# A change to a kernel

A Trainium2 kernel in Tile. Each change is traced through the code before it is run; then its result is given, and at the end why.

## The reference

~~~python
import jax, jax.numpy as jnp
from jax import lax
import numpy as np
D_MODEL = 1024
BATCH = 1
SEQ = 1024
DEPTH = 1
D_MIX = D_MODEL
SB_HEAD_DIM = 64
SB_WIDTH = D_MIX // 2
SB_HEADS = SB_WIDTH // SB_HEAD_DIM
GDN_HEAD_DIM = 128
GDN_WIDTH = D_MIX - SB_WIDTH
GDN_HEADS = GDN_WIDTH // GDN_HEAD_DIM
CONV_WIDTH = 4
CHUNK = 64
BLOCK_Q = 128
EPS = 1e-6
IN_SPLITS = (SB_WIDTH, SB_WIDTH, SB_WIDTH, SB_WIDTH,
             GDN_WIDTH, GDN_WIDTH, GDN_WIDTH, GDN_WIDTH,
             GDN_HEADS, GDN_HEADS)
D_IN = sum(IN_SPLITS)
kernel_name = "hybrid_stickbreak_gated_deltanet_block"
def rmsnorm(x, w):
    x32 = x.astype(jnp.float32)
    y = x32 * lax.rsqrt(jnp.mean(x32 * x32, axis=-1, keepdims=True) + EPS)
    return (y * w.astype(jnp.float32)).astype(x.dtype)
def l2norm(x):
    x32 = x.astype(jnp.float32)
    return x32 * lax.rsqrt(jnp.sum(x32 * x32, axis=-1, keepdims=True) + EPS)
def causal_depthwise_conv(x, w):
    k_taps, t_len = w.shape[0], x.shape[1]
    xp = jnp.pad(x, ((0, 0), (k_taps - 1, 0), (0, 0)))
    out = xp[:, 0:t_len] * w[0]
    for i in range(1, k_taps):
        out = out + xp[:, i:i + t_len] * w[i]
    return out
def stick_breaking_attention(q, k, v):
    t_len, d = q.shape[2], q.shape[3]
    scale = float(1.0 / np.sqrt(d))
    outs = []
    for blk in range(t_len // BLOCK_Q):
        start, end = blk * BLOCK_Q, (blk + 1) * BLOCK_Q
        qb = q[:, :, start:end]
        kb, vb = k[:, :, :end], v[:, :, :end]
        z = jnp.einsum('bhqd,bhkd->bhqk', qb, kb).astype(jnp.float32) * scale
        t_idx = start + jnp.arange(BLOCK_Q)
        s_idx = jnp.arange(end)
        causal = s_idx[None, :] < t_idx[:, None]
        sp = jnp.where(causal, jax.nn.softplus(z), 0.0)
        tail = lax.cumsum(sp, axis=sp.ndim - 1, reverse=True) - sp
        attn = jnp.where(causal, jnp.exp(jax.nn.log_sigmoid(z) - tail), 0.0)
        outs.append(jnp.einsum('bhqk,bhkd->bhqd', attn.astype(v.dtype), vb))
    return jnp.concatenate(outs, axis=2)
def gated_delta_chunked(q, k, v, g, beta):
    out_dtype = v.dtype
    b, h, t_len, dk = q.shape
    dv = v.shape[-1]
    n_chunks = t_len // CHUNK
    q = q.astype(jnp.float32) * float(dk ** -0.5)
    k = k.astype(jnp.float32)
    v = v.astype(jnp.float32)
    resh = lambda a: a.reshape((b, h, n_chunks, CHUNK) + a.shape[3:])
    q, k, v, g, beta = resh(q), resh(k), resh(v), resh(g.astype(jnp.float32)), resh(beta.astype(jnp.float32))
    g = lax.cumsum(g, axis=g.ndim - 1)
    incl = jnp.tril(jnp.ones((CHUNK, CHUNK), dtype=bool))
    strict = jnp.tril(jnp.ones((CHUNK, CHUNK), dtype=bool), k=-1)
    decay = jnp.exp(jnp.where(incl, g[..., :, None] - g[..., None, :], -jnp.inf))
    k_beta = k * beta[..., None]
    v_beta = v * beta[..., None]
    a_mat = jnp.where(strict, jnp.einsum('bhnid,bhnjd->bhnij', k_beta, k) * decay, 0.0)
    eye = jnp.eye(CHUNK, dtype=jnp.float32)
    rhs = jnp.concatenate([v_beta, k_beta * jnp.exp(g)[..., None]], axis=-1)
    sol = lax.linalg.triangular_solve(a_mat + eye, rhs, left_side=True, lower=True,
                                      unit_diagonal=True)
    u, w = sol[..., :dv], sol[..., dv:]
    attn_intra = jnp.where(incl, jnp.einsum('bhnid,bhnjd->bhnij', q, k) * decay, 0.0)
    def step(state, inp):
        q_c, k_c, u_c, w_c, g_c, a_c = inp
        v_new = u_c - jnp.einsum('bhcd,bhde->bhce', w_c, state)
        o_c = jnp.einsum('bhcd,bhde->bhce', q_c * jnp.exp(g_c)[..., None], state) \
            + jnp.einsum('bhij,bhje->bhie', a_c, v_new)
        g_last = g_c[..., -1]
        state = state * jnp.exp(g_last)[..., None, None] + jnp.einsum(
            'bhcd,bhce->bhde', k_c * jnp.exp(g_last[..., None] - g_c)[..., None], v_new)
        return state, o_c
    mv = lambda a: jnp.moveaxis(a, 2, 0)
    state0 = jnp.zeros((b, h, dk, dv), dtype=jnp.float32)
    _, o = lax.scan(step, state0, (mv(q), mv(k), mv(u), mv(w), mv(g), mv(attn_intra)))
    o = jnp.moveaxis(o, 0, 2).reshape(b, h, t_len, dv)
    return o.astype(out_dtype)
def setup_inputs(seed: int = 0) -> dict:
    key = jax.random.key(seed)
    ks = jax.random.split(key, 10)
    f32 = jnp.float32
    x = jax.random.normal(ks[0], (BATCH, SEQ, D_MODEL), f32)
    norm1_w = 1.0 + 0.02 * jax.random.normal(ks[1], (DEPTH, D_MODEL), f32)
    w_in = jax.random.normal(ks[2], (DEPTH, D_MODEL, D_IN), f32) * D_MODEL ** -0.5
    sb_norm_w = 1.0 + 0.02 * jax.random.normal(ks[3], (DEPTH, SB_HEAD_DIM), f32)
    gdn_conv_w = jax.random.normal(ks[4], (DEPTH, CONV_WIDTH, 3 * GDN_WIDTH), f32) * CONV_WIDTH ** -0.5
    gdn_A_log = jnp.log(jax.random.uniform(ks[5], (DEPTH, GDN_HEADS), f32, 1.0, 16.0))
    dt = jnp.exp(jax.random.uniform(ks[6], (DEPTH, GDN_HEADS), f32, float(np.log(1e-3)), float(np.log(1e-1))))
    gdn_dt_bias = dt + jnp.log(-jnp.expm1(-dt))
    gdn_norm_w = 1.0 + 0.02 * jax.random.normal(ks[7], (DEPTH, GDN_HEAD_DIM), f32)
    w_out = jax.random.normal(ks[8], (DEPTH, D_MIX, D_MODEL), f32) * D_MIX ** -0.5
    final_norm_w = 1.0 + 0.02 * jax.random.normal(ks[9], (D_MODEL,), f32)
    return {"x": x, "norm1_w": norm1_w, "w_in": w_in, "sb_norm_w": sb_norm_w,
            "gdn_conv_w": gdn_conv_w, "gdn_A_log": gdn_A_log, "gdn_dt_bias": gdn_dt_bias,
            "gdn_norm_w": gdn_norm_w, "w_out": w_out, "final_norm_w": final_norm_w}
def reference(x, norm1_w, w_in, sb_norm_w, gdn_conv_w, gdn_A_log, gdn_dt_bias,
              gdn_norm_w, w_out, final_norm_w):
    b, t_len, _ = x.shape
    split_idx = [int(s) for s in np.cumsum(IN_SPLITS)[:-1]]
    to_heads = lambda a, n, d: a.reshape(b, t_len, n, d).transpose(0, 2, 1, 3)
    for layer in range(DEPTH):
        h = rmsnorm(x, norm1_w[layer])
        proj = jnp.einsum('btd,de->bte', h, w_in[layer])
        sb_q, sb_k, sb_v, sb_z, g_q, g_k, g_v, g_z, g_b, g_a = jnp.split(proj, split_idx, axis=-1)
        o_sb = stick_breaking_attention(to_heads(sb_q, SB_HEADS, SB_HEAD_DIM),
                                        to_heads(sb_k, SB_HEADS, SB_HEAD_DIM),
                                        to_heads(sb_v, SB_HEADS, SB_HEAD_DIM))
        o_sb = rmsnorm(o_sb.transpose(0, 2, 1, 3), sb_norm_w[layer]).reshape(b, t_len, SB_WIDTH)
        o_sb = o_sb * jax.nn.silu(sb_z)
        qkv = jax.nn.silu(causal_depthwise_conv(jnp.concatenate([g_q, g_k, g_v], axis=-1),
                                                gdn_conv_w[layer]))
        gq, gk, gv = jnp.split(qkv, 3, axis=-1)
        gq = l2norm(to_heads(gq, GDN_HEADS, GDN_HEAD_DIM)).astype(x.dtype)
        gk = l2norm(to_heads(gk, GDN_HEADS, GDN_HEAD_DIM)).astype(x.dtype)
        gv = to_heads(gv, GDN_HEADS, GDN_HEAD_DIM)
        beta = jax.nn.sigmoid(g_b.astype(jnp.float32)).transpose(0, 2, 1)
        decay = (-jnp.exp(gdn_A_log[layer].astype(jnp.float32))
                 * jax.nn.softplus(g_a.astype(jnp.float32) + gdn_dt_bias[layer].astype(jnp.float32)))
        decay = decay.transpose(0, 2, 1)
        o_gdn = gated_delta_chunked(gq, gk, gv, decay, beta)
        o_gdn = rmsnorm(o_gdn.transpose(0, 2, 1, 3), gdn_norm_w[layer]).reshape(b, t_len, GDN_WIDTH)
        o_gdn = o_gdn * jax.nn.silu(g_z)
        mixed = jnp.concatenate([o_sb, o_gdn], axis=-1)
        x = x + jnp.einsum('bte,ed->btd', mixed, w_out[layer])
    return rmsnorm(x, final_norm_w)
_drawn_inputs = setup_inputs
def setup_inputs(seed=0):
    import zlib
    import numpy as np
    out = dict(_drawn_inputs(seed))
    spreads = {}
    factors = {'norm1_w': 3.154, 'sb_norm_w': 6.45, 'gdn_norm_w': 7.69, 'final_norm_w': 2.846}
    for name, (base, spread) in spreads.items():
        noise = np.random.default_rng([zlib.crc32(name.encode()), seed]).standard_normal(out[name].shape)
        drawn = base * np.exp(spread * noise) if base else spread * noise
        out[name] = __import__('jax').numpy.asarray(drawn.astype(out[name].dtype))
    for name, factor in factors.items():
        out[name] = (out[name] * factor).astype(out[name].dtype)
    return out
~~~

## The kernel

This version passes the check below. Parts that the changes do not touch are left out, as marked.

~~~python
import heapq
from contextlib import ExitStack
import numpy as np
import concourse.bass as bass
import concourse.tile as tile
from concourse import mybir
from concourse.masks import make_identity
F32 = mybir.dt.float32
F32R = mybir.dt.float32r
I32 = mybir.dt.int32
AF = mybir.ActivationFunctionType
ALU = mybir.AluOpType
AX = mybir.AxisListType
P = 128
T = 1024
D = 1024
NB = T // P
NK = D // P
SBH = 8
# ... lines 20 to 26 stand in the diff
HOPS = {"A": 145, "G": 75, "P": 197, "V": 130, "S": 900}
TO_PE = 70
PORT = 60
def _rsqrt(V, pool, y, a, n, tag):
    u = pool.tile([P, n], F32, tag=tag, name=tag) if pool else tag
    V.tensor_scalar(y.bitcast(I32), a.bitcast(I32), -0.5, float(0x5F3759DF), ALU.mult, ALU.add)
    for _ in range(3):
        V.scalar_tensor_tensor(u, y, -0.5, y, ALU.mult, ALU.mult)
        V.tensor_tensor(u, u, a, ALU.mult)
        r = V.scalar_tensor_tensor(y, u, 1.5, y, ALU.add, ALU.mult)
    return r
def _rsqrt1(V, y, a, h, u):
    V.tensor_scalar(y.bitcast(I32), a.bitcast(I32), -0.5, float(0x5F3759DF), ALU.mult, ALU.add)
    V.tensor_scalar(h, a, -0.5, None, ALU.mult)
    for _ in range(3):
        V.scalar_tensor_tensor(u, y, h, y, ALU.mult, ALU.mult)
        V.scalar_tensor_tensor(y, u, 1.5, y, ALU.add, ALU.mult)
class Op:
    def __init__(self, eng, ins, cost, prio, seq, table):
        self.eng, self.ins, self.cost, self.prio, self.seq, self.table = eng, ins, cost, prio, seq, table
        self.waits, self.ready, self.end, self.users, self.followers, self.begun = 0, 0.0, None, [], [], False
        self.port = False
class Region:
    def __init__(self, shape, space, before):
        self.free = int(np.prod(shape[1:]))
        self.space = space
        n = 1 if space == bass.MemoryType.PSUM else 4 * self.free if space == "SB" else -(-self.free * shape[0] // 16)
        self.writer = np.full(n, -1, np.int64)
        self.mark = np.zeros(n, bool)
        self.reads, self.ops, self.before, self.prev, self.held = [], [], before, None, False
    def ids(self, ap):
# ... lines 58 to 61 left out
        if self.space == "SB":
            p0 = off // self.free
            first = np.arange(p0 // 32, (p0 + ap.ap[0][1] - 1) // 32 + 1) * self.free + off % self.free
            dims = [(s, n) for s, n in ap.ap[1:] if s]
        else:
            first = np.array([off])
            if dims and dims[-1][0] == 1 and dims[-1][1] % 16 == 0:
                dims[-1] = (16, dims[-1][1] // 16)
        for s, n in dims:
            first = np.add.outer(first, s * np.arange(n)).ravel()
# ... lines 72 to 74 left out
class Pool:
    def __init__(self, ck, pool, space="SB", before=()):
        self.ck, self.pool, self.space, self.before = ck, pool, space, list(before)
        self.slots, self.all, self.last = {}, [], {}
    def tile(self, shape, dtype, name, tag=None, bufs=1, turn=False):
        if tag is None:
            t = self.pool.tile(shape, dtype, name=name)
        else:
            t = self.pool.tile(shape, dtype, tag=tag, bufs=bufs, name=name)
        key = tag or name
        slots = self.slots.setdefault(key, [])
        before = list(self.before)
        if len(slots) == bufs:
            old = slots[0] if turn else next((r for r in slots if r.idle(self.ck.now)), slots[0])
            slots.remove(old)
            before += old.ops
        r = Region(shape, self.space, before)
        r.prev = self.last.get(key)
        self.last[key] = r
        slots.append(r)
        self.all.append(r)
        self.ck.regions[t.tensor.name] = r
        return t
    def room(self, tag, bufs):
        slots = self.slots.get(tag, ())
        return len(slots) < bufs or any(r.idle(self.ck.now) for r in slots)
    def ops(self):
        return [o for r in self.all for o in r.ops]
class Model:
    def __init__(self, engines):
        self.now, self.events, self.seq = 0.0, [], 0
        self.regions = {}
        self.heads = {e: [] for e in "VAGS"}
        self.busy = {e: False for e in "VAGS"}
        self.order = {e: [] for e in "VAGS"}
        self.pe, self.pe_busy, self.pe_began, self.table, self.dma = [], False, 0.0, None, 0.0
        self.prio, self.pe_rows = 0, 128
        self.held = {"V": 0.0, "G": 0.0}
        for e, real in engines.items():
            setattr(self, e, Recorder(self, e, real))
    def at(self, t, f, *args):
        self.seq += 1
        heapq.heappush(self.events, (t, self.seq, f, args))
    def hold(self, held, *tiles):
        for t in tiles:
            self.regions[t.tensor.name].held = held
    def advance(self):
        t, _, f, args = heapq.heappop(self.events)
# ... lines 123 to 206 left out
    def start(self, eng):
# ... lines 208 to 219 left out
        if op.port:
            wait = max(0.0, self.held["G" if eng == "V" else "V"] - self.now)
# ... lines 222 to 232 left out
    def pull(self):
        if self.pe and not self.pe_busy and not self.pe[0].waits:
# ... lines 235 to 237 left out
            at = max(self.now, op.ready, self.pe_began + op.load)
# ... lines 239 to 250 left out
class Recorder:
    def __init__(self, model, eng, real):
        self.model, self.eng, self.real = model, eng, real
# ... lines 254 to 270 left out
    if eng == "V" and name in ("tensor_scalar", "tensor_copy") and outs[0].space != bass.MemoryType.PSUM and outs[0].shape[-1] % 2 == 0:
# ... lines 272 to 308 left out
class Stream:
    def __init__(self, gen, prio, other):
        self.gen, self.prio, self.other = gen, prio, other
        self.waits, self.gate = [], None
    def ready(self, ck):
        if self.gate and not self.gate():
            return False
        return all(o.end is not None and o.end + HOPS[o.eng] + TO_PE <= ck.now for o in self.waits)
# ... lines 317 to 329 left out
        ck.prio = s.other
# ... lines 331 to 343 left out
def block(tc, xT_d, x_d, n1_d, wE_d, wC_d, conv_d, alog_d, dtb_d, mixw_d, wo_d, fnw_d, out_d):
    nc = tc.nc
    ck = Model({"V": nc.vector, "A": nc.scalar, "G": nc.gpsimd, "P": nc.tensor, "S": nc.sync})
    V, A, G, TE, S = ck.V, ck.A, ck.G, ck.P, ck.S
    with ExitStack() as top:
# ... lines 349 to 355 left out
        ps = open_pool("ps", bass.MemoryType.PSUM)
        def pst(tag, bufs):
            return ps.tile([P, 512], F32, tag=tag, bufs=bufs, name=tag)
        pp = lambda: pst("pp", 2)
        pc = lambda: pst("pc", 1)
        pz = lambda: pst("pz", 4)
        po = lambda: pst("po", 1)
        step = cst.tile([P, 512], F32, name="step")
# ... lines 364 to 392 left out
        pr = open_pool("pr", side="right")
# ... lines 394 to 397 left out
        s0 = open_pool("s0", ctx=s0_ctx)
        s1 = open_pool("s1", ctx=s1_ctx, side="right")
        class Columns:
            def __init__(self, e):
                self.e, self.raw, self.hl = e, [], []
            def load(self):
                ck.prio, prio = WEIGHTS, ck.prio
                for u in range(2):
                    r = pr.tile([P, 512], F32, tag="wer", bufs=2, name="wer")
                    S.dma_start(r, wE_d[self.e, :, u * 512:u * 512 + 512])
                    self.raw.append(r)
                ck.prio = prio
            def split(self):
                ck.prio, prio = WEIGHTS, ck.prio
                r = self.raw[len(self.hl)]
                h = pr.tile([P, 4, P], F32R, tag="weh", bufs=3, name="weh")
                l = pr.tile([P, 4, P], F32R, tag="wel", bufs=3, name="wel")
                hf = h.rearrange("p k e -> p (k e)")
                A.activation(hf, r, AF.Copy)
                G.tensor_tensor(l.rearrange("p k e -> p (k e)"), r, hf.bitcast(F32), ALU.subtract)
                self.hl.append((h, l))
                ck.prio = prio
        def mm3(out, lh, ll, rh, rl, start, stop):
            TE.matmul(out, lh, rh, start=start, stop=False)
            TE.matmul(out, lh, rl, start=False, stop=False)
            TE.matmul(out, ll, rh, start=False, stop=stop)
        sm = at_.tile([P, 384], F32, tag="sg2", name="sm")
        ones, triu = [at_.tile([P, P * n], F32, tag=f"sg{n - 1}", name="one")[:, 0:P] for n in (1, 2)]
# ... lines 426 to 431 stand in the diff
            n = 3 - len(tags)
            t = [at_.tile([P, n, 512], F32R, tag=tag, bufs=bufs, name="xt") for tag, bufs in tags]
            return t[0][:, 0, :], t[-1][:, n - 1, :]
        rows = (("v2a", 2), ("cc", 2), ("cc", 2), ("sg7", 1))
        xt = {"1": [sums([t]) for t in (("kh", 1), ("kl", 1), ("q2", 1), ("v2a", 2))],
              "2": [sums(t) for t in [[("ah", 2), ("al", 2)], [("ah", 2), ("al", 2)], [("sg6", 1), ("sg5", 1)], [("sg4", 1), ("sg3", 1)]]]}
        lower, upper = slice(0, 512), slice(512, T)
        xt["4"] = [(xh[:, k, upper], xl[:, k, upper]) for k in range(4)]
        qp = [pp(), pp(), pz(), pz(), pz(), pz(), pc(), po()]
        for _ in range(8):
# ... lines 442 to 448 stand in the diff
            V.tensor_tensor(c[:, 1, :], w[:, 0:n], c[:, 0, :].bitcast(F32), ALU.subtract)
            return c
        raw, cols0 = {}, {}
        korder = (0, 4, 1, 5, 2, 6, 3, 7)
        for k in korder:
            r = raw[k] = s0.tile([P, T], F32, tag="r", bufs=NK, name="r")
            n1k = n1[:, k:k + 1]
            for u in range(1 if k else 2):
                hs = slice(512 * u, T if k else 512 * u + 512)
                S.dma_start(r[:, hs], xT_d[k * P:(k + 1) * P, hs])
                if u == 0:
                    cols0[k] = columns(k, 0)
                if k == 0 and u == 0:
                    S.dma_start(n1, n1_d)
                if k > 3:
                    A.activation(r[:, upper], r[:, upper], AF.Copy, scale=n1k)
                    A.activation(xh[:, k, lower], r[:, lower], AF.Copy, scale=n1k)
                    A.activation(xh[:, k, upper], r[:, upper], AF.Copy)
                    V.scalar_tensor_tensor(xl[:, k, lower], r[:, lower], n1k, xh[:, k, lower].bitcast(F32), ALU.mult, ALU.subtract)
                    V.tensor_tensor(xl[:, k, upper], r[:, upper], xh[:, k, upper].bitcast(F32), ALU.subtract)
                else:
                    A.activation(xh[:, k, hs], r[:, hs], AF.Copy, scale=n1k)
                    V.scalar_tensor_tensor(xl[:, k, hs], r[:, hs], n1k, xh[:, k, hs].bitcast(F32), ALU.mult, ALU.subtract)
            for b in range(6):
                bs = slice(b * P, (b + 1) * P)
                mm3(qp[b][:, 0:264], xh[:, k, bs], xl[:, k, bs], cols0[k][:, 0, :], cols0[k][:, 1, :], k == 0, k == 7)
        S.dma_start(alog, alog_d.partition_broadcast(P))
        S.dma_start(dtb, dtb_d.partition_broadcast(P))
        for b in range(6, NB):
# ... lines 478 to 492 stand in the diff
        _rsqrt(V, None, rstd, ssx, NB, ux)
# ... lines 494 to 507 stand in the diff
            ck.prio = COMBINED
            V.tensor_tensor(b11, b12, b11, ALU.subtract)
# ... lines 510 to 515 stand in the diff
        def first(f, *args, **kw):
            ck.prio, prio = BANK, ck.prio
            f(*args, **kw)
            ck.prio = prio
        VT = [dict(tag=t, bufs=n) for t, n in (('kt', 2), ('sqh', 1), ('wer', 2), ('kt', 2), ('wer', 2))]
        def v_evac(pt, b, col, h0):
            src = pt[:, col:col + 256].rearrange("p (h d) -> p h d", d=SBD)
            v2 = pr.tile([P, 4, 2, SBD], F32R, **VT[(b + h0 // 4) % 5], name="v2e")
            A.activation(v2[:, :, 0, :], src, AF.Copy, scale=rstd[:, b:b + 1])
            V.scalar_tensor_tensor(v2[:, :, 1, :], src, rstd[:, b:b + 1], v2[:, :, 0, :].bitcast(F32), ALU.mult, ALU.subtract)
            S.dma_start(v_s[b, :, h0:h0 + 4, :, :].bitcast(F32), v2.bitcast(F32))
        def diagonal(g):
            dg = at_.tile([P, 2, P], F32, tag="oe", bufs=2, name="dg")
            V.tensor_tensor(dg, ident.unsqueeze(1).to_broadcast([P, 2, P]),
                            rstd[:, 2 * g:2 * g + 2].unsqueeze(2).to_broadcast([P, 2, P]), ALU.mult)
            return dg
        def row_scale(half, dgs):
            rp = pz()
            for g, dg in enumerate(dgs):
                TE.matmul(rp[:, 256 * g:256 * g + 256], ones, dg.rearrange("p b t -> p (b t)"), start=True, stop=True)
            V.tensor_copy(rbc[:, 512 * half:512 * half + 512], rp)
        for b in range(NB):
            pt = qp[b]
            if b < 3:
                pt = pr.tile([P, 264], F32, tag="weh", bufs=3, name="vr")
# ... lines 541 to 543 left out
        def values(n):
            pt = (pp, pp, pz, pz, pz, pc, po, pp)[n]()
            b = (n + 4) % NB
            bs = slice(b * P, (b + 1) * P)
            for k in range(NK):
                mm3(pt[:, 0:256], xh[:, k, bs], xl[:, k, bs], cols1[k][:, 0, :], cols1[k][:, 1, :], k == 0, k == NK - 1)
                if n > 3 and k % 2:
                    yield
            v_evac(pt, b, 0, 4)
        for n in range(4):
            for _ in values(n):
# ... lines 555 to 560 left out
        gd = open_pool("gd", ctx=gdn_ctx, before=s0.ops())
        gi, xinv = [], []
        def inverse_tiles():
            s1_ctx.close()
            gi.append(open_pool("gi", ctx=gdn_ctx, before=s1.ops(), side="right"))
            xinv.extend(gi[0].tile([P, 4, P], F32, name=f"xinv{i}") for i in range(2))
# ... lines 567 to 573 stand in the diff
        def decays(me):
            n32 = GH * NB
            V.tensor_tensor(xg, ga[:, :, 4:8].rearrange("p c h -> p h c"), dtb.unsqueeze(2).to_broadcast([P, GH, NB]), ALU.add)
            V.scalar_tensor_tensor(ab, xg, -1.0, xg, ALU.mult, ALU.max)
            A.activation(ug, ab, AF.Exp, scale=-1.0)
            A.activation(ea, alog, AF.Exp)
            V.tensor_scalar(y1, ug, 2.0, None, ALU.add)
# ... lines 581 to 583 left out
            V.tensor_scalar(hn, y2, 1.0 / 17.0, 1.0 / 15.0, ALU.mult, ALU.add)
            for c in (13.0, 11.0, 9.0, 7.0, 5.0, 3.0, 1.0):
                V.tensor_tensor(hn, hn, y2, ALU.mult)
                V.tensor_scalar(hn, hn, 1.0 / c, None, ALU.add)
            V.tensor_tensor(hn, hn, y1, ALU.mult)
            V.tensor_scalar(xg, xg, 0.0, None, ALU.max)
            V.scalar_tensor_tensor(hn, hn, 2.0, xg, ALU.mult, ALU.add)
            r = V.scalar_tensor_tensor(hn, hn, -1.0, ea.unsqueeze(2).to_broadcast([P, GH, NB]), ALU.mult, ALU.mult)
            hf = hn.rearrange("p h c -> p (h c)")
            yield r
            gp = pz()
            TE.matmul(gp[:, 0:n32], triu, hf, start=True, stop=True)
            TE.matmul(gp[:, n32:2 * n32], ones, hf, start=True, stop=True)
# ... lines 597 to 602 stand in the diff
            V.tensor_tensor(gl, gl, fl(cum), ALU.subtract)
            V.tensor_scalar(gl, gl, 0.0, None, ALU.min)
            A.activation(fl(gsc["kd"]), gl, AF.Exp)
            yield V.tensor_scalar(gsc["neg"], gsc["eg"], -1.0, None, ALU.mult)
            ct = pz()
            TE.transpose(ct[0:n32, 0:P], fl(cum), ident)
            TE.transpose(ct[0:n32, P:2 * P], fl(gsc["eg"]), ident)
# ... lines 610 to 612 left out
            yield
            me.other = DECAYS
            for h in range(GH):
                for g in range(2):
# ... lines 617 to 625 stand in the diff
            me.other = DELTA + 0.7
            flags["dec"] = True
        def k_evac(i):
            def evac(pt, half):
                hs = slice(half * 512, (half + 1) * 512)
                lo = pr.tile([P, 512], F32R, tag="kt", bufs=2, name="kt")
                kt = lo.bitcast(F32)
                first(V.tensor_tensor, kt, pt, rbc[:, hs], ALU.mult)
                hi = pr.tile([P, 512], F32R, tag="sqh", bufs=1, name="sqh")
                A.activation(hi, kt, AF.Copy)
                G.tensor_tensor(lo, kt, hi.bitcast(F32), ALU.subtract)
                S.dma_start(qk_s[4 + i, 0, :, hs].bitcast(F32), hi.bitcast(F32))
                return S.dma_start(qk_s[4 + i, 1, :, hs].bitcast(F32), lo.bitcast(F32))
            return evac
        def q_evac(i):
            def evac(pt, half):
# ... lines 642 to 649 stand in the diff
        gate7 = []
        def z_evac(i):
            n = (i + 4) % NK
            def evac(pt, half):
                hs = slice(half * 512, (half + 1) * 512)
                zt = pr.tile([P, 512], F32, tag="kt", bufs=2, name="zt")
                first(V.tensor_tensor, zt, pt, rbc[:, hs], ALU.mult)
                zs = pr.tile([P, 512], F32, tag="sqh", bufs=1, name="zs")
                A.activation(zs, zt, AF.Sigmoid)
                r = G.tensor_tensor(zt, zt, zs, ALU.mult)
                if i == NK - 1:
                    gate7.append(zt)
                    return r
# ... lines 663 to 672 stand in the diff
                ac = pre[:, 3:515]
                if half == 0:
                    V.memset(pre[:, 0:3], 0.0)
                else:
                    A.activation(pre[:, 0:3], edge, AF.Copy)
                first(V.tensor_tensor, ac, pt, rbc[:, half * 512:(half + 1) * 512], ALU.mult)
                if half == 0:
                    A.activation(edge, pre[:, 512:515], AF.Copy)
# ... lines 681 to 688 stand in the diff
                    dst = gst[h]["kq"][half][:, :, 1 - kind, :]
                ac = ac.rearrange("p (c t) -> p c t", c=4)
# ... lines 691 to 734 stand in the diff
            for step in ORDER:
                if step[0] == "G" and len(step) == 2:
                    h = int(step[1])
# ... lines 738 to 785 stand in the diff
                        if k < 3:
                            yield
                    if n == 0:
                        u, v = [gd.tile([P, 512], F32, tag="kn", bufs=4, turn=True, name="wc1") for _ in range(2)]
                        ck.hold(True, u, v)
                        first(A.activation, u, bank, AF.Copy)
                    elif n == 1:
                        first(V.tensor_tensor, v, bank, u, ALU.add)
                    elif n == 3:
                        first(V.tensor_tensor, u, bank, v, ALU.add)
                    else:
# ... lines 797 to 806 stand in the diff
                            for i in range(2):
                                S.dma_start(r[:, i, :], xT_d[(k + i) * P:(k + i + 1) * P, upper])
                                A.activation(xh[:, k + i, upper], r[:, i, :], AF.Copy, scale=n1[:, k + i:k + i + 1])
                                V.scalar_tensor_tensor(xl[:, k + i, upper], r[:, i, :], n1[:, k + i:k + i + 1], xh[:, k + i, upper].bitcast(F32), ALU.mult, ALU.subtract)
                    yield
                pairs[0] -= 1
                if not pairs[0]:
                    flags["sums"] = True
                return nxt
# ... lines 816 to 831 stand in the diff
                        yield lambda: ps.room("pp", 2)
                        pt = pp()
                        for k in range(NK):
                            n = 8 * half + k
                            if n == 2:
                                nxt = take()
                                load(nxt, 2)
                            if n == 8:
                                split(nxt, 1)
                            if n == 12:
                                split(nxt, 2)
                            h, l = cols.hl[k // 4]
                            mm3(pt, h[:, k % 4, :], l[:, k % 4, :], xh[:, k, hs], xl[:, k, hs], k == 0, k == NK - 1)
                            if k < NK - 1:
                                yield
# ... lines 847 to 856 stand in the diff
                        yield
                if nxt is None:
                    nxt = take()
                    if nxt is None and todo:
                        yield lambda: any(ok() for _, ok in todo)
                        nxt = take()
                    load(nxt, 2)
                    split(nxt, 2)
# ... lines 865 to 868 left out
        def delta_pre():
            yield lambda: "v0" in flags
            yield from decays(pre)
            for h in range(GH):
                yield from until(f"G{h}1")
                yield lambda: h < 2 or f"c{2 * h - 3}" in flags
                yield from gdn_norms(h)
# ... lines 876 to 879 left out
        def delta_late():
# ... lines 881 to 889 left out
            fl = lambda t: t.rearrange("p h c -> p (h c)")
# ... lines 891 to 902 left out
        def delta_scan():
# ... lines 904 to 915 left out
            fl = lambda t: t.rearrange("p h c -> p (h c)")
# ... lines 917 to 919 left out
        def gdn_norms(h):
            ss = gd.tile([P, NB], F32, tag="ss", name="ss")
            kns = []
            for g in range(2):
                kns.append(gd.tile([P, 4, P], F32, tag="kn", bufs=4, turn=True, name="kn"))
# ... lines 925 to 957 left out
        def gdn_pre(h, g):
            kq, mr2b = gst[h]["kq"][g], gst[h, g]["mr2b"]
# ... lines 960 to 969 left out
        def gdn_late(h, g):
            st = gst[h, g]
            kq, vt, nk = gst[h]["kq"][g], gst[h]["vt"], st["nk"]
            nkv = gd.tile([P, 4, P], F32, tag="nkv", bufs=2, turn=True, name="nkv")
            S.dma_start(nkv, cum_s[1, h, 4 * g:4 * g + 4].partition_broadcast(P))
            at = gd.tile([P, 4, P], F32, tag="at", bufs=2, turn=True, name="at")
# ... lines 976 to 1029 left out
        def gdn_inv(h):
            nms = [gst[h, g]["nm"] for g in range(2)]
            nm = lambda r, c, cols: nms[c // 4][r, c % 4, cols]
            W = xinv[2]
# ... lines 1034 to 1079 left out
        def gdn_chain(h, g):
            st = gst[h, g]
            kq, kn, nkv, at = gst[h]["kq"][g], st["kn"], st["nkv"], st["at"]
# ... lines 1083 to 1086 left out
            for j in range(4):
                c = 4 * g + j
                bank = pc()
# ... lines 1090 to 1133 left out
        def attention():
            yield lambda: "dec" in flags and "sums" in flags
            for i in range(2):
                ccs.append(at_.tile([P, T + 1], F32, tag="cc", bufs=2, name="cc"))
# ... lines 1138 to 1183 left out
        def pair(h, p):
# ... lines 1185 to 1249 left out
        def factors():
            for j, p in [(0, 3), (1, 3), (2, 3)] + [(3, p) for p in range(4)]:
# ... lines 1252 to 1254 left out
                src, dst = [(d[j] if j < 3 else d[j, p]).rearrange("p h t -> (p h t)" if j < 3 else "h t -> (h t)").rearrange("(q f) -> q f", f=m) for d in (ss_s, rs_s)]
# ... lines 1256 to 1271 left out
            wh, wl = [pool.tile([P, D], F32R, name=f"wo{n}{k}") for n in "hl"]
# ... lines 1273 to 1352 left out
        def product():
            ys = {}
            for b, half in halves():
# ... lines 1356 to 1360 left out
                last = b == NB - 1
# ... lines 1362 to 1369 left out
                for n, k in [(n, k) for n in range(len(parts)) for k in ks]:
# ... lines 1371 to 1378 left out
                    pt = ys[b, n]
# ... lines 1380 to 1406 left out
        fill = Stream(projections(), 100, RESULT)
# ... lines 1408 to 1416 left out
def kernel(x, norm1_w, w_in, sb_norm_w, gdn_conv_w, gdn_A_log, gdn_dt_bias, gdn_norm_w, w_out, final_norm_w):
# ... lines 1418 to 1422 left out
    args = [nc.dram_tensor(n, a.shape, mybir.dt.from_np(a.dtype), kind="ExternalInput").ap() for n, a in arrays.items()]
    args.append(nc.dram_tensor("out", (T, D), F32, kind="ExternalOutput").ap())
# ... lines 1425 to 1442 left out
~~~

## The check

Each version is built for the chip and then run in the instruction-level simulator with its race detector on. The run must end, and the outputs must be finite and agree with the reference within bounds. A version can fail by a data race, a semaphore race, a deadlock, NaN or inf, wrong values, a read of memory that it has not written, or a refusal by the build. The simulator fills memory that was never written with NaN and refuses most reads of bytes that still belong to an earlier tile. Tile gives a tile its slot at its first write; tiles of one tag take their slots in the order in which the code first writes them, while other ready work may be reordered; a deadlock over slots is found when the kernel is built.

## Change 1, to the kernel above

~~~diff
--- before.py
+++ after.py
@@ -20,7 +20,7 @@
 SBD = 64
 GH = 4
 EPS = 1e-6
-ORDER = "Wq0 Wk0 Wq2 Wk2 G0 G1 G2 G3 z0 z1 z2 z3 z4 z5 z6 z7".split()
+ORDER = "G01+G00 a0+a1 a2+a3 G02+k0 G11 k1 G10 G12 k2 G2 k3 G3 z0 z1 z2 z3 z4 z5 z6 z7".split()
 WINDOWS = 6
 OUT_WEIGHTS, DELTA, WEIGHTS, COMBINED, BANK, WINDOW, OUTPUT, RESULT, DECAYS = -1, 0, 2, 3, 5, 10, 12, 20, 25
 SAME = 130
@@ -426,6 +426,7 @@
         ga = sm[:, 0:64].rearrange("p (b e) -> p b e", e=8)
         xg, ab, ug, y1, y2, hn = [sm[:, 64 + 32 * i:96 + 32 * i].rearrange("p (h c) -> p h c", h=GH) for i in range(6)]
         gl, ssx, ux, ea = sm[:, 256:288], sm[:, 288:296], sm[:, 296:304], sm[:, 304:308]
+        ncum = sm[:, 308:340].rearrange("p (h c) -> p h c", h=GH)
         V.memset(ones, 1.0)
         G.affine_select(triu, ones, pattern=[[1, P]], compare_op=ALU.is_ge, fill=0.0, base=0, channel_multiplier=-1)
         def sums(tags):
@@ -442,7 +443,8 @@
             TE.matmul(qp[7][:, 0:P], ident, ident, start=True, stop=True)
         def columns(k, part):
             n = 264 - 8 * part
-            w = s0.tile([P, 264], F32, tag="w", bufs=7, name="w")
+            last = part == 1 and k == NK - 1
+            w = (pr if last else s0).tile([P, 264], F32, **(dict(tag="wel", bufs=3) if last else dict(tag="w", bufs=7)), name="w")
             c = (s0, s1)[part].tile([P, 2, n], F32R, tag="c", bufs=NK, name="c")
             S.dma_start(w[:, 0:n], wC_d[:, k, 264 * part:264 * part + n])
             A.activation(c[:, 0, :], w[:, 0:n], AF.Copy)
@@ -478,15 +480,15 @@
             bs = slice(b * P, (b + 1) * P)
             for k in korder:
                 mm3(qp[b][:, 0:264], xh[:, k, bs], xl[:, k, bs], cols0[k][:, 0, :], cols0[k][:, 1, :], k == 0, k == 7)
+        cols1 = []
         for b in range(NB):
+            if b == 5:
+                cols1 = [columns(k, 1) for k in range(NK)]
             tag, bufs = rows[b % 4]
             xr = at_.tile([P, T], F32, tag=tag, bufs=bufs, name="xr")
             S.dma_start(xr, x_d[b * P:(b + 1) * P, :])
             A.activation(xr, xr, AF.Square, accum_out=ssx[:, b:b + 1])
         xt["3"] = [sums([t]) for t in rows]
-        ck.prio = 1
-        cols1 = [columns(k, 1) for k in range(NK)]
-        ck.prio = 0
         S.dma_start(conv, conv_d)
         S.dma_start(mixw, mixw_d)
         V.tensor_scalar(ssx, ssx, 1.0 / D, EPS, ALU.mult, ALU.add)
@@ -494,14 +496,14 @@
         V.tensor_scalar(rs8, rstd, 0.125, None, ALU.mult)
         V.tensor_scalar(ns8, rstd, -0.125, None, ALU.mult)
         def hilo(dst, src, scale):
-            ck.prio = COMBINED
+            ck.prio, prio = COMBINED, ck.prio
             if scale is None:
                 A.activation(dst[0], src, AF.Copy)
                 V.tensor_tensor(dst[1], src, dst[0].bitcast(F32), ALU.subtract)
             else:
                 A.activation(dst[0], src, AF.Copy, scale=scale)
                 V.scalar_tensor_tensor(dst[1], src, scale, dst[0].bitcast(F32), ALU.mult, ALU.subtract)
-            ck.prio = 0
+            ck.prio = prio
         for k in range(4):
             b11, b12, b21, b22 = raw[k][:, lower], raw[k][:, upper], raw[k + 4][:, lower], raw[k + 4][:, upper]
             na, nb = n1[:, k:k + 1], n1[:, k + 4:k + 5]
@@ -510,6 +512,7 @@
             V.scalar_tensor_tensor(b12, b12, na, b22, ALU.mult, ALU.subtract)
             V.scalar_tensor_tensor(b22, b11, na, b22, ALU.mult, ALU.subtract)
             V.scalar_tensor_tensor(b21, b21, nb, b22, ALU.mult, ALU.add)
+            ck.prio = 0
             hilo(xt["1"][k], b11, na)
             hilo(xt["2"][k], b22, None)
             hilo(xt["3"][k], b12, None)
@@ -567,7 +570,7 @@
             xinv.append(gi[0].tile([P, NB, 64], F32, name="w64"))
             for t in xinv:
                 G.memset(t, 0.0)
-        edge = gd.tile([P, 3], F32, name="edge")
+        edges = gd.tile([P, 2, 3], F32, name="edge")
         flags = {"v0": True}
         gst = {}
         busy = {**{f"w{b}": 0 for b in range(NB)}, "T": 0, "al": 0, "po": 0, "oe": 0}
@@ -597,6 +600,7 @@
             cum = gsc["cum"]
             fl = lambda t: t.rearrange("p h c -> p (h c)")
             V.tensor_copy(fl(cum), gp[:, 0:n32])
+            V.tensor_scalar(fl(ncum), fl(cum), -1.0, None, ALU.mult)
             V.tensor_copy(gl, gp[:, n32:2 * n32])
             A.activation(fl(gsc["eg"]), fl(cum), AF.Exp)
             A.activation(fl(gsc["egl"]), gl, AF.Exp)
@@ -617,9 +621,9 @@
                     hc = slice(4 * g, 4 * g + 4)
                     dt = gd.tile([P, 4, P], F32, tag="dt", bufs=4, turn=True, name="dt")
                     S.dma_start(dt, cum_s[0, h, hc].partition_broadcast(P))
-                    G.tensor_tensor(dt, dt, cum[:, h, hc].unsqueeze(2).to_broadcast([P, 4, P]), ALU.subtract)
-                    G.affine_select(dt, dt, pattern=[[0, 4], [1, P]], compare_op=ALU.is_ge, fill=-1e4, base=0, channel_multiplier=-1)
-                    A.activation(dt, dt, AF.Exp)
+                    G.affine_select(dt, dt, pattern=[[0, 4], [1, P]], compare_op=ALU.is_ge, fill=-1e30, base=0, channel_multiplier=-1)
+                    for j in range(4):
+                        A.activation(dt[:, j, :], dt[:, j, :], AF.Exp, bias=ncum[:, h, 4 * g + j:4 * g + j + 1])
                     S.dma_start(dt_s[h, g], dt)
                     yield
             A.activation(gsc["beta"], ga[:, :, 0:4].rearrange("p c h -> p h c"), AF.Sigmoid)
@@ -642,8 +646,8 @@
                 hs = slice(half * 512, (half + 1) * 512)
                 hi = pr.tile([P, 512], F32R, tag="sqh", bufs=1, name="sqh")
                 lo = pr.tile([P, 512], F32R, tag="kt", bufs=2, name="kt")
-                A.activation(hi, pt, AF.Copy)
-                V.tensor_tensor(lo, pt, hi.bitcast(F32), ALU.subtract)
+                first(A.activation, hi, pt, AF.Copy)
+                first(V.tensor_tensor, lo, pt, hi.bitcast(F32), ALU.subtract)
                 S.dma_start(qk_s[i, 0, :, hs].bitcast(F32), hi.bitcast(F32))
                 return S.dma_start(qk_s[i, 1, :, hs].bitcast(F32), lo.bitcast(F32))
             return evac
@@ -663,10 +667,10 @@
                 return S.dma_start(gate_s[n, :, hs], zt)
             return evac
         def g_evac(h, kind):
-            if kind == 1:
-                gst[h] = dict(kq=[])
+            st = gst.setdefault(h, dict(kq={}))
+            edge = edges[:, kind % 2]
             if kind == 2:
-                gst[h]["vt"] = gd.tile([P, NB, P], F32, tag="vt", name="vt")
+                st["vt"] = gd.tile([P, NB, P], F32, tag="vt", name="vt")
             wv = conv[:, 4 * kind + h, :]
             def evac(pt, half):
                 pre = gd.tile([P, 515], F32, tag="pre", bufs=2, name="pre")
@@ -681,8 +685,8 @@
                 first(A.activation, pt, pre[:, 0:512], AF.Copy, scale=wv[:, 0:1])
                 for i in range(1, 4):
                     first(V.scalar_tensor_tensor, ac if i == 3 else pt, pre[:, i:i + 512], wv[:, i:i + 1], pt, ALU.mult, ALU.add)
-                if kind == 1:
-                    gst[h]["kq"].append(gd.tile([P, 4, 2, P], F32, tag="kq", bufs=5, name="kq"))
+                if kind < 2 and half not in st["kq"]:
+                    st["kq"][half] = gd.tile([P, 4, 2, P], F32, tag="kq", bufs=5, name="kq")
                 if kind == 2:
                     dst = gst[h]["vt"][:, 4 * half:4 * half + 4, :]
                 else:
@@ -691,44 +695,63 @@
                 A.activation(dst, ac, AF.Sigmoid)
                 return G.tensor_tensor(dst, dst, ac, ALU.mult)
             return evac
+        def block_of(name):
+            n = int(name[1])
+            return {"k": n, "G": 4 + 4 * int(name[-1]) + n, "z": 16 + (n + 4) % NK, "a": 24 + n}[name[0]]
+        def evac_of(name):
+            n = int(name[1])
+            return g_evac(n, int(name[2])) if name[0] == "G" else {"k": k_evac, "z": z_evac, "a": q_evac}[name[0]](n)
         class Pair:
-            def __init__(self, kind, i):
-                self.names = [f"{kind}{i}", f"{kind}{i + 1}"]
-                self.evacs = [{"k": k_evac, "q": q_evac}[kind](i + n) for n in range(2)]
-                self.e = {"k": 0, "q": 24}[kind] + i
-                self.hl, self.a, self.s = [], [], None
+            def __init__(self, names):
+                self.names = names
+                self.evacs, self.hl, self.a, self.s = [], [], [], None
             def load(self):
                 ck.prio, prio = WEIGHTS, ck.prio
-                t = gd.tile([P, 2, 512], F32, tag="kq", bufs=5, name="wp")
-                ck.hold(True, t)
-                S.dma_start(t.rearrange("p a n -> p (a n)"), wE_d[self.e + len(self.a) // 2])
-                self.a += [t[:, 0, :], t[:, 1, :]]
+                e = block_of(self.names[len(self.a) // 2])
+                if not self.a:
+                    t = gd.tile([P, 2, 512], F32, tag="vt", name="wp")
+                    S.dma_start(t.rearrange("p a n -> p (a n)"), wE_d[e])
+                    self.tiles = [t]
+                    self.a += [t[:, 0, :], t[:, 1, :]]
+                else:
+                    for i in range(2):
+                        t = gd.tile([P, 512], F32, tag="nkv", bufs=2, turn=True, name="wp")
+                        S.dma_start(t, wE_d[e, :, 512 * i:512 * i + 512])
+                        self.tiles.append(t)
+                        self.a.append(t)
+                ck.hold(True, *self.tiles)
                 ck.prio = prio
+            def sums(self):
+                if self.s is None:
+                    ck.prio, prio = WEIGHTS, ck.prio
+                    a11, a12, a21, a22 = self.a
+                    s1, s2 = self.s = [gd.tile([P, 512], F32, tag="at", bufs=2, turn=True, name="ws") for _ in range(2)]
+                    ck.hold(True, s1, s2)
+                    V.tensor_tensor(s1, a21, a22, ALU.add)
+                    V.tensor_tensor(s2, a11, s1, ALU.subtract)
+                    V.tensor_tensor(a21, a21, a11, ALU.subtract)
+                    self.src = [a11, s2, a12, a21, a22, s1, s2]
+                    ck.prio = prio
             def split(self):
                 ck.prio, prio = WEIGHTS, ck.prio
                 a11, a12, a21, a22 = self.a
                 n = len(self.hl)
                 if n == 1:
-                    s = gd.tile([P, 2, 512], F32, tag="kq", bufs=5, name="ws")
-                    ck.hold(True, s)
-                    s1, s2 = s[:, 0, :], s[:, 1, :]
-                    V.tensor_tensor(s1, a21, a22, ALU.add)
-                    V.tensor_tensor(s2, a11, s1, ALU.subtract)
-                    V.tensor_tensor(a21, a21, a11, ALU.subtract)
-                    self.s = s
-                    self.src = [a11, s2, a12, a21, a22, s1, s2]
+                    self.sums()
                 src = self.src[n] if n else a11
                 h = pr.tile([P, 4, P], F32R, tag="weh", bufs=3, name="weh")
                 l = pr.tile([P, 4, P], F32R, tag="wel", bufs=3, name="wel")
                 hf = h.rearrange("p k e -> p (k e)")
                 A.activation(hf, src, AF.Copy)
-                G.tensor_tensor(l.rearrange("p k e -> p (k e)"), src, hf.bitcast(F32), ALU.subtract)
+                V.tensor_tensor(l.rearrange("p k e -> p (k e)"), src, hf.bitcast(F32), ALU.subtract)
                 self.hl.append((h, l))
                 if n == 2:
                     V.tensor_tensor(self.src[6], a12, self.src[6], ALU.add)
-                    ck.hold(False, a11)
+                    ck.hold(False, self.tiles[0])
                 if n == 4:
-                    ck.hold(False, a21)
+                    ck.hold(False, *self.tiles[1:])
+                if n == 6:
+                    ck.hold(False, *self.s)
                 ck.prio = prio
         def projections():
             todo = []
@@ -738,48 +761,44 @@
                     todo += [(f"G{h}{kind}", (lambda h=h: h < 2 or f"i{2 * h - 4}" in flags)) for kind in (1, 0, 2)]
                 else:
                     todo.append((step, lambda: True))
-            pairs = [sum(step[0] == "W" for step in ORDER)]
+            pairs = [sum("+" in step for step in ORDER)]
             def take():
                 for n, (name, ok) in enumerate(todo):
                     if ok():
                         del todo[n]
-                        if name[0] == "W":
-                            return name, Pair(name[1], int(name[2]))
-                        if name[0] == "G":
-                            e = 4 + 4 * int(name[2]) + int(name[1])
-                        else:
-                            e = 16 + (int(name[1]) + 4) % NK
-                        cols = Columns(e)
+                        if "+" in name:
+                            return name, Pair(name.split("+"))
+                        cols = Columns(block_of(name))
                         cols.load()
                         return name, cols
                 return None
             def load(nxt, n):
-                while nxt and nxt[0][0] == "W" and len(nxt[1].a) < 2 * n:
+                while nxt and "+" in nxt[0] and len(nxt[1].a) < 2 * n:
                     nxt[1].load()
             def split(nxt, n):
                 while nxt and len(nxt[1].hl) < n:
                     nxt[1].split()
-            def pair(name, p):
+            def pair(p):
                 part = lambda k0, hs: lambda k: (xh[:, k0 + k, hs], xl[:, k0 + k, hs])
                 b = [part(0, lower), lambda k: xt["2"][k], part(4, lower), lambda k: xt["3"][k],
                      lambda k: xt["4"][k], lambda k: xt["1"][k], part(4, upper)]
                 nxt = None
                 for n in range(7):
                     if n < 5:
-                        split((name, p), n + 3)
+                        split((None, p), n + 3)
                     if n == 1:
                         nxt = take()
                         load(nxt, 1)
-                    if n == 4:
+                    if n == 3:
                         load(nxt, 2)
+                    if n == 5 and nxt and "+" in nxt[0]:
+                        nxt[1].sums()
                     if n > 4:
                         split(nxt, n - 4)
-                    if n in (2, 5):
-                        yield lambda: ps.room("po", 1)
-                        bank = po()
-                    else:
-                        yield lambda: ps.room("pp", 2)
-                        bank = pp()
+                    tag, bufs = {2: ("pz", 4), 4: ("pz", 4), 5: ("po", 1), 6: ("pc", 1)}.get(n, ("pp", 2))
+                    yield lambda: ps.room(tag, bufs)
+                    bank = pst(tag, bufs)
+                    ck.hold(True, bank)
                     for k in range(4):
                         h, l = p.hl[n]
                         mm3(bank, h[:, k, :], l[:, k, :], *b[n](k), k == 0, k == 3)
@@ -797,10 +816,13 @@
                         if n == 5:
                             first(V.tensor_tensor, v, bank, v, ALU.add)
                         first(V.tensor_tensor, bank, bank, v if n == 6 else u, ALU.add)
+                        if n < 5:
+                            p.evacs.append(evac_of(p.names[n // 4]))
                         i, half = {2: (0, 0), 4: (1, 0), 5: (1, 1), 6: (0, 1)}[n]
                         flags[p.names[i] + ".0" * (1 - half)] = p.evacs[i](bank, half)
+                    ck.hold(False, bank)
                     if n == 6:
-                        ck.hold(False, u, v, p.s)
+                        ck.hold(False, u, v)
                     if n == 4 and pairs[0] == 1:
                         for k in range(0, 4, 2):
                             r = gd.tile([P, 2, 512], F32, tag="kq", bufs=5, name="xb")
@@ -816,16 +838,18 @@
             nxt = take()
             load(nxt, 2)
             split(nxt, 2)
+            dgs = [diagonal(0), diagonal(1)]
             for n in range(4, NB):
-                if n in (4, 6):
-                    row_scale(n // 2 - 2, [diagonal(n - 4), diagonal(n - 3)])
                 yield from values(n)
+                if n < 6:
+                    row_scale(n - 4, dgs)
+                    dgs = [diagonal(2), diagonal(3)]
             inverse_tiles()
             while nxt:
                 name, cols = nxt
                 fill.prio = 100
-                if name[0] == "W":
-                    nxt = yield from pair(name, cols)
+                if "+" in name:
+                    nxt = yield from pair(cols)
                 else:
                     for half in range(2):
                         hs = slice(half * 512, (half + 1) * 512)
@@ -847,10 +871,7 @@
                         if half == 0:
                             if name[0] == "G" and name[2] == "2":
                                 yield lambda: name[1] == "0" or f"q{2 * int(name[1]) - 1}" in flags
-                            if name[0] == "G":
-                                ev = g_evac(int(name[1]), int(name[2]))
-                            else:
-                                ev = z_evac(int(name[1]))
+                            ev = evac_of(name)
                         if half and name[0] == "G" and name[1] > "1":
                             yield lambda: f"c{2 * int(name[1]) - 4}" in flags
                         flags[name if half else name + ".0"] = ev(pt, half)
~~~

### Trace

1. The diff, in order.
- `ORDER`: mixed pairs `G01+G00`, `a0+a1`, `a2+a3`, `G02+k0`; k1 to k3 become single projections.
- `ncum` = `sm[:, 308:340]`.
- `columns`: the last `w` moves to `pr` tag `wel`. `cols1` is created at b == 5.
- `hilo` saves and restores the priority.
- `edge` becomes `edges` [P,2,3].
- Decays: the subtraction becomes an activation bias; fill is -1e30.
- `q_evac` issues through `first`. `g_evac` uses a dict `kq`.
- `Pair`: weights in tags `vt` and `nkv`, sums in `at`, split subtraction on V.
- `pair`: banks pp, pz, po, pc, held; evacs made at n=2 and n=4.
- `row_scale` runs after `values`.

2. `sm` has 384 columns. `ea` ends at 308 and `ncum` takes 308:340, so nothing overlaps. `V.tensor_scalar(fl(ncum), fl(cum), -1.0, ...)` writes it after `cum` is copied from `gp` and before the loop reads it. `sm` also holds `ga`, which the beta sigmoid reads after the loop, so the tile's lifetime is no longer than before. This closes.

3. Decay values. `dt[p,c,t]` = cum[t]; `affine_select` keeps t >= p and puts -1e30 elsewhere. The bias adds -cum[p] for chunk 4g+j as a [P,1] operand, the form of ACTIVATE's per-partition bias in the Trainium skill's ScalarE page. Kept entries give exp(cum[t]-cum[p]); masked ones give exp(-1e30 + small) = 0. These equal the old values.

4. `columns`: for k=7, part 1, `n` = 256 and w is [P,264] in `wel`, smaller than the [P,4,P] tiles there. Its readers A and V are emitted at once, before any weight split writes `wel`. The other fifteen `w` tiles rotate over seven slots, each read directly after its DMA. `cols1` is built before `values` reads it.

5. `hilo`: the caller sets COMBINED for the four V operations, then the new `ck.prio = 0` precedes the calls. Each call restores 0, the old value after a call.

6. Block numbers. G01 gives 4+4*1+0 = 8 and G00 gives 4, as the old formula 4+4*kind+h does. a0 to a3 give 24 to 27, k0 gives 0. Both `Columns` and `Pair` read a block as two 512-column halves, k 0-3 and k 4-7, so any two blocks can be paired.

7. Evac pairing. n=2 appends `evac_of(names[0])` and calls half 0 of it; n=4 appends `names[1]` and calls its half 0; n=5 is names[1] half 1; n=6 is names[0] half 1. For G01+G00, both convolutions are open at once. Could one overwrite the other's edge? `edges[:, kind % 2]` gives 1 for kind 1 and 0 for kind 0. This closes. `kq[0]` is made at n=2 by kind 1 and reused at n=4 by kind 0; `kq[1]` is made at n=5 and reused at n=6. Slots in columns `1 - kind` stay distinct.

8. `vt`, one slot. Does G02's output tile wait on pair weights not yet read? For the pair G02+k0, loop n=0 runs `split` to three: indices 0 to 2 read a11, then a12, and index 2 ends with `self.src[6]` = a12 + s2. Everything on `tiles[0]` is emitted there; the output tile is created at n=2. The next pair's load at n=1 also follows it. Closed.

9. `nkv`, two slots: a22 is the fifth source (index 4), split at loop n=2. The next pair's second load is at n=3. `at`, two slots: s1 and s2 are split up to index 6 at loop n=4; the next `sums()` is at n=5. Both orders are right. The first pair, before `values`, splits two items: index 1 calls `sums()` with all four parts loaded.

10. `weh`/`wel`, three slots. At n=1 the fourth split reuses index 0, whose matmuls were emitted at n=0. At n=5 the next item's first split reuses index 4, emitted at n=4; at n=6 index 5. No cycle.

11. `kn`, four slots. u and v hold two, and `gdn_norms(0)` can now run during later pairs and keep two until the chains. Pair 2's u, v plus kn0, kn1 make four; pair 3 takes the pair's freed slots since slots come from a free pool. Head 1's norms need G11, after the last pair. So four suffice.

12. `kq`, five slots: head 0 has two; the xb reloads at the last pair's n=4 add two, read at once. `pairs[0]` starts at 4 and is 1 in the fourth pair, so xh upper is restored after the n=4 matmuls, the last users of xt["4"]. Products 5 and 6 use xt["1"] and the restored upper half of k 4-7, which was never replaced.

13. Banks. `bank` is gated by `ps.room` and held until evacuated, across the yields. pc has one slot; can `gdn_chain` call `pc()` inside that span? Head 0's chain needs the values of G02, whose first half is flagged at n=2 and whose second half is flagged at n=6, after the last use of pc by a pair. What `delta_late` and `delta_scan` wait for is left out; if they start on `G02.0`, the `at` and `pc` slots could be crossed. The printed lines show no such start. po is used by attention only after "sums", set when all pairs end.

14. Flags. q's are renamed a; `q1`, `q3` and `q5` gate the vt of later heads, so the rename removes a collision with the projection flags. q0 to q3 finish before "sums", so attention cannot begin before them. k1 to k3 now come after "sums"; attention's waits on k are in lines left out.

15. `row_scale`: diagonals 0,1 are used at n=4, 2,3 at n=5; the last two built are written and unread, harmless. `rbc` is complete before any evac. Evac operands: V reads one PSUM tensor and G none; l is SBUF, legal on V.

16. Forecast. Slot order, indices and values all close on printed lines. The riskiest new access is the vt tile written by G02 while its own pair's weights used that slot; the split up to index 2 at n=0 closes it. Residual risk lies in the unprinted waits for k and for the head 0 late work. A pass is expected.

Verdict before the run: it passes the check (chance of passing: 73 in 100).

### Result

The version passed the check.

## Why change 1 passed

A near version produced NaN or inf:

~~~text
NonfiniteError: dt.float32@dt_981_set:[[512, 128], [1, 128]]_acted has 6303 nonfinite elements, 38.470458984375%
~~~

From that version to this one:

~~~diff
--- before.py
+++ after.py
@@ -622,7 +622,7 @@
                     dt = gd.tile([P, 4, P], F32, tag="dt", bufs=4, turn=True, name="dt")
                     S.dma_start(dt, cum_s[0, h, hc].partition_broadcast(P))
+                    G.affine_select(dt, dt, pattern=[[0, 4], [1, P]], compare_op=ALU.is_ge, fill=-1e30, base=0, channel_multiplier=-1)
                     for j in range(4):
                         A.activation(dt[:, j, :], dt[:, j, :], AF.Exp, bias=ncum[:, h, 4 * g + j:4 * g + j + 1])
-                    G.affine_select(dt, dt, pattern=[[0, 4], [1, P]], compare_op=ALU.is_ge, fill=0.0, base=0, channel_multiplier=-1)
                     S.dma_start(dt_s[h, g], dt)
                     yield
~~~

The added bias form would most easily break on the entries with t < p. Each kept entry is exp(cum[t] - cum[p]) with t >= p. `cum` falls along a chunk because every decay is negative, so this exponent is at most about zero. For t < p the exponent is positive and can be large enough to overflow fp32.

The line that keeps it right is `G.affine_select(... fill=-1e30 ...)`, placed before the loop of `A.activation(... AF.Exp, bias=ncum[...])`. It replaces every t < p entry, and exp(-1e30 - cum[p]) is 0.

The near version ran Exp on all entries and selected with `fill=0.0` afterwards. Its message names an ACT output with 6303 nonfinite elements, 38.47% of 128 × 128 = 16384. One 128 by 128 block has 8128 entries with t < p, so the masked triangle alone can hold them all. The message names no source line, but only these lines differ.

The rule comes from the message: inf in an ACT output is refused, even where a later select would overwrite it. The kernel before the change also selected before Exp, with `fill=-1e4` after an explicit subtraction. What the late select would give on a chip is not run.

The trace in hindsight. The forecast was right. Step 3 decided it: masked entries are -1e30 before Exp and become 0. It did not ask what Exp would give if unmasked, so the overflow risk went unnamed, and step 16 ranked the `vt` slot as riskiest instead. Step 12 is false in "the restored upper half of k 4-7": the `xb` loop `range(0, 4, 2)` restores k 0 to 3, and the upper half of k 4 to 7 needs no restoring. Step 11 rested on a guess about a free pool, and step 13 on left-out waits. The pass settles both for this build and simulator run, and also the waits on k1 to k3 that step 14 left open.

To carry over. When a subtraction is folded into the bias of an Exp, check that entries whose exponent can be large and positive are masked before the Exp, since the check refuses inf in the Exp's output even if a later select overwrites it.
